# A change to a kernel

A Trainium2 kernel in raw Bass. Each change is traced through the code before it is run; then its result is given, and at the end why.

## The inputs

From the reference program:

~~~python
D_MODEL = 1024
BATCH = 1
SEQ = 512
DEPTH = 2
N_MEM = 256
HEAD_DIM = 64
ROPE_DIM = HEAD_DIM // 4
ROPE_THETA = 500000.0
RMS_EPS = 1e-6
N_TOK_HEADS = 12
N_MEM_HEADS = 4
MIX_WIDTH = (N_TOK_HEADS + N_MEM_HEADS) * HEAD_DIM
MEM_Q = N_MEM_HEADS * HEAD_DIM
D_FF = ((8 * D_MODEL // 3 + 255) // 256) * 256
Q_BLOCK = 128
DSA_KV_RANK = 128
DSA_NOPE = HEAD_DIM - ROPE_DIM
IDX_HEADS = 8
IDX_DIM = 64
DSA_TOPK_MAX = 256
DSA_COLS = [N_TOK_HEADS * HEAD_DIM, DSA_KV_RANK, ROPE_DIM,
            IDX_HEADS * IDX_DIM, IDX_DIM, IDX_HEADS, MEM_Q]
NSA_GROUPS = 2
NSA_HPG = N_TOK_HEADS // NSA_GROUPS
CMP_LEN = 32
CMP_STRIDE = 16
CMP_HIDDEN = 128
SLC_LEN = 64
SLC_TOP_MAX = 16
WIN = 512
NSA_Q_BLOCK = 64
FORCE_SCORE = 1e9
NSA_KV = NSA_GROUPS * HEAD_DIM
NSA_COLS = [N_TOK_HEADS * HEAD_DIM, NSA_KV, NSA_KV, NSA_KV, NSA_KV, NSA_KV, NSA_KV,
            N_TOK_HEADS * 3, MEM_Q]
N_A = (DEPTH + 1) // 2
N_B = DEPTH // 2
N_MIXERS = 2
N_GLA_LAYERS = (DEPTH + 1) // 2
def setup_inputs(seed=0):
    out = dict(first_inputs(seed))
    for name, value in second_inputs(seed + 1).items():
        if name != "x":
            out[name + "_2"] = value
    return out
def setup_inputs(seed=0):
    import zlib
    import numpy as np
    out = dict(_drawn_inputs(seed))
    spreads = {}
    factors = {'mem_norm': 8.0,
     'dsa_ckv_norm': 4.453,
     'nsa_cmp_pos_k': 64.0,
     'gla_b_gate_up_2': 8.0,
     'swa_sinks_2': 8.0,
     'ffn_norm': 3.913,
     'nsa_cmp_pos_v': 5.606,
     'nsa_cmp_k_w1': 4.038,
     'nsa_cmp_k_w2': 3.84}
    for name, (base, spread) in spreads.items():
        noise = np.random.default_rng([zlib.crc32(name.encode()), seed]).standard_normal(out[name].shape)
        drawn = base * np.exp(spread * noise) if base else spread * noise
        out[name] = __import__('jax').numpy.asarray(drawn.astype(out[name].dtype))
    for name, factor in factors.items():
        out[name] = (out[name] * factor).astype(out[name].dtype)
    return out
~~~

## The kernel

This version passes the check below. Parts that the changes do not touch are left out, as marked.

~~~python
from contextlib import ExitStack
import numpy as np
import concourse.bass as bass
from concourse import mybir
F32 = mybir.dt.float32
F32R = mybir.dt.float32r
BF16 = mybir.dt.bfloat16
I32 = mybir.dt.int32
ALU = mybir.AluOpType
ACT = mybir.ActivationFunctionType
AX = mybir.AxisListType
P = 128
SEQ, D, N_MEM, DEPTH = 512, 1024, 256, 2
KT = D // P
TT = SEQ // P
HD, ROPE = 64, 16
# ... lines 17 to 21 left out
N_CMP = (SEQ - 32) // 16 + 1
# ... lines 23 to 79 left out
JOB, CHUNK, SMALL = {}, {}, {}
_chunks = _small = 0
for _n, (_name, _c) in enumerate(JOBS):
    JOB[_name], CHUNK[_name], SMALL[_name] = _n, _chunks, _small
# ... lines 84 to 103 left out
UNITS = [("dsa", 48), ("mem0", 16), ("nsa0", 54), ("nsa1", 54), ("mem1", 16), ("swa0", 32), ("swa1", 32)]
UNIT0 = {n: sum(c for _, c in UNITS[:k]) for k, (n, _) in enumerate(UNITS)}
STAGED = {"dsa": 0, "mem0": 12, "nsa0": 16, "nsa1": 22, "mem1": 28, "swa0": 32, "swa1": 40}
PER_PAIR = {n: 18 if n.startswith("nsa") else 8 for n, _ in UNITS}
STREAMS = [[("dsa", 6, 0), ("mem0", 1, 0), ("mem0", 1, 1)],
           [("nsa0", 3, 0), ("nsa1", 3, 0), ("mem1", 1, 0), ("mem1", 1, 1)],
           [("swa0", 4, 0), ("swa1", 4, 0)]]
def attention_unit(kind, u):
    if kind.startswith("nsa"):
        hh, r = divmod(u, 9)
        return (hh, (r - 1) // 2, 1 + (r - 1) % 2) if r else (hh, 0, 0)
    return u // 4, u % 4, 1
def compressed(kind, u):
    return kind.startswith("nsa") and u % 9 == 0
def slot_of(kind, u):
    return u % (9 if kind.startswith("nsa") else 8)
# ... lines 120 to 125 stand in the diff
        per = PER_PAIR[kind]
        follow = passes[n + 1] if n + 1 < len(passes) else None
        if n == 0:
            begin(lambda u: (kind, pair, u, 0))
        if pairs > 1:
            with eng.Fori(0, pairs - 1) as i:
                pair_of_heads(per, lambda u: (kind, pair, u, i) if u < per else (kind, pair, u - per, i + 1))
        def at(u):
            if u < per:
                return kind, pair, u, pairs - 1
            return (follow[0], follow[2], u - per, 0) if follow else None
# ... lines 137 to 145 left out
def program(nc, A):
    with ExitStack() as ctx:
        def sb(name, shape, dt=F32, where=ctx):
            return where.enter_context(nc.sbuf_tensor(name, shape, dt))
        def sem(name):
            return ctx.enter_context(nc.semaphore(name))
# ... lines 152 to 186 left out
            act_hi = sb("act_hi", [P, FT, SEQ], F32R, s)
            act_lo = sb("act_lo", [P, FT, SEQ], F32R, s)
        with ExitStack() as s:
            q1 = sb("q1", [P, 6, SEQ], where=s)
            qmem1 = sb("qmem1", [P, 2, SEQ], where=s)
# ... lines 192 to 198 stand in the diff
            c_scale = sb("c_scale", [P, TT, 1], where=s)
            cmp_hk = sb("cmp_hk", [P, 2 * N_CMP], where=s)
            with ExitStack() as s2:
                cmp_hv = sb("cmp_hv", [P, 2, TT, 32], where=s2)
            nsa_mask = sb("nsa_mask", [P, SEQ], BF16, s)
# ... lines 204 to 212 left out
            with ExitStack() as s2:
                cmp_w1 = [sb(f"cmp_w1{c}", [P, CMP_PAIRS, P], where=s2) for c in "kv"]
                cmp_x = [sb(f"cmp_x{c}", [P, CMP_PAIRS, 2, N_CMP], where=s2) for c in "kv"]
            q_nsa = sb("q_nsa", [P, TOK_HEADS, SEQ], F32R, s)
            rstd_nsa = sb("rstd_nsa", [P, SEQ], where=s)
# ... lines 218 to 277 left out
        masks_b = sb("masks_b", [P, 2 * P + TT * 32], BF16)
        ident_b = sb("ident_b", [P, P], BF16)
# ... lines 280 to 300 left out
        q_plain, q_pos0 = diag, spare
        bank = [ctx.enter_context(nc.psum_tensor(f"bank{b}", [P, SEQ], F32)) for b in range(8)]
        score_bank, probT_bank, o_bank = bank[2:4] + bank[0:2], bank[4:6], bank[6:8]
# ... lines 304 to 324 left out
        evacuated = [sem(f"evacuated{b}") for b in range(2)]
# ... lines 326 to 337 left out
        ckv_normed, roped = sem("ckv_normed"), sem("roped")
# ... lines 339 to 341 left out
        q_staged, pos0_staged = sem("q_staged"), sem("pos0_staged")
        q_rounded, q_split, k_rounded, k_split = sem("q_rounded"), sem("q_split"), sem("k_rounded"), sem("k_split")
        scores_ready, max_ready, probs_ready = sem("scores_ready"), sem("max_ready"), sem("probs_ready")
# ... lines 345 to 366 left out
        def wait_evacuated(eng, name, later=0):
            n = JOB[name]
            eng.wait_ge(evacuated[n % 2], n // 2 + 1 + later)
# ... lines 370 to 375 left out
        def of(name):
            return bank[JOB[name] % 2]
# ... lines 378 to 407 left out
        def both_groups(raw, hi):
            for g in range(2):
                rows, others = slice(HD * g, HD * g + HD), slice(HD - HD * g, P - HD * g)
                for to in (rows, others):
                    yield raw[rows, :], hi[rows, g, :], hi[to, g, :], (to, g)
        def both_heads(kind, j, tile):
            q = split_queries(kind)[0]
            for hh in range(2):
                rows, others = slice(HD * hh, HD * hh + HD), slice(HD - HD * hh, P - HD * hh)
# ... lines 417 to 419 left out
        def _(sp):
            def load(t, per=0, i=0):
                if per or t >= RAW:
                    sp.wait_ge(lo_ready, t - RAW + 1 + per * i)
                src = A["weights"][t] if not per else \
                    A["weights"][bass.ds(i * per + t, 1)].rearrange("a p n -> p (a n)")
                sp.dma_start(w_raw[:, t % RAW, :], src).then_inc(raw_loaded[t % RAW], 16)
# ... lines 427 to 430 left out
            for dst, src in ((ident[:, :], A["ident"]), (masks[:, :], A["masks"]), (perm[:, :], A["perm"]), (rope_c[:, :], A["rope_c"]),
                             (rope_s[:, :], A["rope_s"])):
                sp.dma_start(dst, src).then_inc(consts_in, 16)
            load(2)
            sp.dma_start(memx[:, :, :], A["memT"]).then_inc(mem_in, 16)
            for dst, src in ((w_uk[:, :], A["w_uk"]), (w_uv[:, :], A["w_uv"]), (sinks[:, :], A["sinks"])):
                sp.dma_start(dst, src).then_inc(consts_in, 16)
# ... lines 438 to 445 left out
        def _(pool):
# ... lines 447 to 461 left out
            def stage(hh, kind, pair, u, i):
                rows = slice(HD * hh, HD * hh + HD)
                before = STAGED[kind] + 2 * pair + hh + 2 * i
                if not isinstance(before, int) or before:
                    pool.wait_ge(q_staged, before)
                if kind.startswith("mem"):
                    wait_evacuated(pool, f"q{kind}.{pair}")
# ... lines 469 to 478 stand in the diff
            def attention_begin(at):
                for hh in range(2):
                    stage(hh, *at(0))
            def add_sink(kind, pair, u, i):
                head, four = heads_before(kind, u), slice(slot_of(kind, u), slot_of(kind, u) + TT)
                pool.wait_ge(sink_ready, head + 1 + 2 * i)
                nc.gpsimd.tensor_tensor(oscale[:, four], psum_p[:, four], sinkexp[:, four], ALU.add).then_inc(sum_ready, 1)
            def pair_of_heads(per, at):
                for hh in range(2):
                    half = range(hh * per // 2, (hh + 1) * per // 2)
                    if at(0)[0].startswith("swa"):
                        add_sink(*at(half[0]))
                    if at(per):
                        kind, pair, u, i = at(half[-1])
                        pool.wait_ge(scores_ready, UNIT0[kind] + pair * per + u + 1 + per * i)
                        stage(hh, *at(per))
# ... lines 495 to 550 left out
        def _(pe):
            def bank_free(n, per=0, i=0):
                if per or n >= 2:
                    pe.wait_ge(evacuated[n % 2], n // 2 + per // 2 * i)
# ... lines 555 to 564 left out
            def filler(n, out):
                for _ in range(n):
                    nc.tensor.matmul(out[:, 0:3 * P], ident_b[:, :], masks_b[:, :], start=True, stop=True)
# ... lines 568 to 621 left out
            def sum_of(job, sources, n=SEQ, inverse=True, fill=0):
# ... lines 623 to 628 left out
                if inverse:
                    filler(fill, bank[4])
                    inverse_roots(job, n)
            def spread(out, by_token, tiles=TT):
                for a in range(tiles):
                    r = nc.tensor.matmul(out[:, a * P:(a + 1) * P], by_token[:, a:a + 1].to_broadcast([P, P]), ident[:, :], start=True, stop=True)
# ... lines 635 to 640 left out
            def sum_squares(name, n=SEQ):
                post = name in SUMMED
                if post:
                    filler(11, bank[4])
# ... lines 645 to 669 left out
            def scores(kind, pair, u, i):
                hh, qt, br = attention_unit(kind, u)
                per, o, l = PER_PAIR[kind], HD * hh, int(kind[3]) if kind[3:] else 0
                g = UNIT0[kind] + pair * per + u
                out = score_bank[bank_of(kind, u)]
                if u % (per // 2) == 0:
# ... lines 676 to 685 stand in the diff
                n = len(kts) * P
                if kind.startswith("mem"):
                    nc.tensor.matmul(out[:, 0:n], q_plain[o:o + HD, qt * P:(qt + 1) * P], k_mem[o:o + HD, l, pair, :],
                                     start=True, stop=True).then_inc(scores_ready, 1)
                    return
                q = staged(kind)[:, hh, qt * P:(qt + 1) * P]
                if kind == "dsa":
                    ks = [k[:, 0:n] for k in k_dsa]
                elif kind.startswith("swa"):
                    ks = [k[:, l, kts[0] * P:(qt + 1) * P] for k in k_swa]
                else:
# ... lines 697 to 703 stand in the diff
                g = UNIT0[kind] + pair * per + u
                pe.wait_ge(probs_ready, g + 3 + per * i)
                pe.wait_ge(probT_ready[g % 2], g // 2 + 1 + per // 2 * i)
                for n in range(1 if compressed(kind, u) else len(key_tiles(kind, qt, br))):
                    r = nc.tensor.transpose(probT_bank[g % 2][:, n * P:(n + 1) * P], prob[:, g % 2, n * P:(n + 1) * P], ident[:, :])
                r.then_inc(transposed, 1)
            def values(kind, pair, u, i):
                hh, qt, br = attention_unit(kind, u)
# ... lines 712 to 718 left out
                if compressed(kind, u):
# ... lines 720 to 723 left out
                for n, kt in enumerate(kts):
                    if kind == "dsa":
                        v = dsa_v[:, kt, :]
                    elif kind.startswith("mem"):
                        v = v_mem[:, l, kt, (2 * pair + hh) * HD:(2 * pair + hh + 1) * HD]
                    elif kind.startswith("swa"):
                        v = sv[:, kt, l * HD:(l + 1) * HD]
                    else:
                        v = v_nsa[:, kt, (br - 1) * P + l * HD:(br - 1) * P + (l + 1) * HD]
# ... lines 733 to 738 stand in the diff
                    scores(*at(u))
                filler({"dsa": 0, "nsa0": 3, "swa0": 13}[at(0)[0]], o_bank[1])
                for u in range(2):
                    transposes(*at(u))
# ... lines 743 to 749 left out
            def concat(prefix, kind, units):
                o_tok = output_of(kind)
                pe.wait_ge(o_done, 2 + units)
                for j in range(KT):
                    name = f"{prefix}.{j}"
                    if j >= 2:
                        filler(2, bank[2])
# ... lines 757 to 760 left out
            def up(prefix, tiles, norm):
                n0, t0 = JOB[f"{prefix}.0"], CHUNK[f"{prefix}.0"]
                def products(u, i=0):
                    bank_free(n0 + u, 4, i)
                    chunk_ready(t0 + u, 4, i)
                    out = bank[(n0 + u) % 2][:, :]
# ... lines 767 to 776 left out
            def up_late(prefix, tiles, norm):
                n0, t0 = JOB[f"{prefix}.0"], CHUNK[f"{prefix}.0"]
                def tile(u, i=0):
                    bank_free(n0 + u, 4, i)
                    chunk_ready(t0 + u, 4, i)
                    return bank[(n0 + u) % 2][:, :]
# ... lines 783 to 812 left out
            pe.sem_inc(transposed, 2)
            pe.sem_inc(pv_done, 2)
# ... lines 815 to 841 left out
            pe.wait_ge(roped, 1)
            to_tokens("widx", kx)
            turn("qidx3")
            def first_index_scores():
                pe.wait_ge(roped, 5)
                pe.wait_ge(kidx_copied, 1)
                index_scores(1)
            def scores_after_filler():
                filler(14, index_bank(4))
# ... lines 851 to 874 left out
            column_tile("q0.0")
            column_tile("q0.1")
            pe.wait_ge(idx_relu, 3 * IDX_HEADS)
            for j in range(2, 6):
                turn(f"q0.{j - 2}")
# ... lines 880 to 889 stand in the diff
                for name in ("q0.5", "qmem0.1"):
                    wait_evacuated(pe, name)
            attention_stream(pe, STREAMS[0], lambda at: attention_begin(at, banks_free), pair_of_heads)
            for l in range(DEPTH):
                if l == 1:
                    def hidden(c, name):
                        bank_free(JOB[name])
                        pe.wait_ge(cmp_built, 4 * (c + 1))
                        for p_ in range(CMP_PAIRS):
                            r = nc.tensor.matmul(of(name)[:, 0:2 * N_CMP], cmp_w1[c][:, p_, :],
# ... lines 900 to 908 left out
                    column_tile("q1.0")
                    rope("ks")
                    column_tile("q1.1")
                    hidden(0, "cmp_hk")
                    rope("kw")
                    column_tile("q1.2")
                    hidden(1, "cmp_hv")
                    column_tile("q1.3")
                    bank_free(JOB["cmp_k"])
                    wait_evacuated(pe, "cmp_hk")
                    nc.tensor.matmul(of("cmp_k")[:, 0:2 * N_CMP], cmp_w2k[:, :], cmp_hk[:, :], start=True, stop=True).then_inc(small_done, 1)
# ... lines 920 to 925 left out
                    rope("q1.0")
                    column_tile("q1.4")
                    rope("q1.1")
                    column_tile("q1.5")
                    rope("q1.2")
                    token_tiles("vsw.a", 0, (0, 1))
                    rope("q1.3")
                    token_tiles("vsw.b", 2, (2, 3))
                    rope("q1.4")
# ... lines 935 to 939 left out
                    pe.wait_ge(roped, len(ROPES))
# ... lines 941 to 943 left out
                    def banks_free():
                        for name in ("gatesT", "qmem1.1"):
                            wait_evacuated(pe, name)
# ... lines 947 to 1044 left out
            for l in range(DEPTH):
                if l == 1:
# ... lines 1047 to 1056 left out
                    def banks_free():
                        for j in (KT - 2, KT - 1):
                            wait_evacuated(pe, f"sq{j}")
# ... lines 1060 to 1071 left out
        def _(act):
            following = [0]
            def split(t, per=0, i=0):
# ... lines 1075 to 1077 left out
                nc.scalar.activation(w_hi[:, t % RING, :], w_raw[:, t % RAW, :], ACT.Copy).then_inc(hi_ready, 1)
# ... lines 1079 to 1082 left out
            def product(name, c=None):
                n = dict(JOBS)[name]
                if n:
                    split_ahead(CHUNK[name] + n - 1)
                wait_product(act, name)
            def move(name, out, src=None, func=ACT.Copy, **how):
                product(name)
                nc.scalar.activation(out, of(name)[:, 0:SEQ] if src is None else src, func, **how).then_inc(evacuated[JOB[name] % 2], 1)
            def square(k, name, src, n=SEQ, ready=None, later=0):
# ... lines 1092 to 1094 left out
                nc.scalar.activation(square_of(name, k, n), src, ACT.Square).then_inc(sq_done, 1)
            def deviation(job, n=SEQ, scale=1.0):
# ... lines 1097 to 1101 left out
                nc.scalar.activation(root[:, 0:n // P], of(job)[:, 0:n // P], ACT.Sqrt, scale=scale, bias=eps[:, 0:1]).then_inc(evacuated[JOB[job] % 2], 1)
# ... lines 1103 to 1110 left out
            def move_now(name, out, src=None, **how):
                wait_product(act, name)
                nc.scalar.activation(out, of(name)[:, 0:SEQ] if src is None else src, ACT.Copy, **how).then_inc(evacuated[JOB[name] % 2], 1)
# ... lines 1114 to 1141 left out
            def round_queries(kind, j, tile):
                for part, hi, _ in both_heads(kind, j, tile):
                    nc.scalar.activation(hi, part, ACT.Copy).then_inc(q_rounded, 1)
            def round_keys(raw, hi):
                for part, _, to, _ in both_groups(raw, hi):
                    nc.scalar.activation(to, part, ACT.Copy).then_inc(k_rounded, 1)
# ... lines 1148 to 1163 left out
            def move_transposed(kind, pair, u, i):
# ... lines 1165 to 1169 left out
                nc.scalar.activation(probT[:, g % 2, 0:n], probT_bank[g % 2][:, 0:n], ACT.Copy).then_inc(probT_ready[g % 2], 1)
# ... lines 1171 to 1182 left out
            def concat(prefix, n):
                hi, _ = concat_of(n)
                for j in range(KT):
                    name = f"{prefix}.{j}"
                    product(name)
                    nc.scalar.activation(hi[:, j, :], of(name)[:, :], ACT.Copy).then_inc(cat_rounded, 1)
# ... lines 1189 to 1197 left out
            def up_gated(l):
                t0 = CHUNK[f"up{l}.0"]
                def body(i, ahead):
                    for f in range(2):
# ... lines 1202 to 1207 left out
                        nc.scalar.activation(act_hi[:, bass.ds(2 * i + f, 1), :].rearrange("p a n -> p (a n)"), tmp[:, f, :], ACT.Copy).then_inc(act_rounded, 1)
                loop(t0, FT // 2, 4, body)
            def up_relu(l, half):
                t0, n0 = CHUNK[f"mup{l}{half}.0"], JOB[f"mup{l}{half}.0"]
                c0 = 2 * FT + HALF_FT * (2 * l + half)
                def body(i, ahead):
                    for f in range(4):
# ... lines 1215 to 1217 left out
                        nc.scalar.activation(sq[:, f % 2, :], bank[(n0 + f) % 2][:, :], ACT.Relu).then_inc(relu_done, 1)
                        act.wait_ge(act_made, c0 + f + 1 + 4 * i)
                        nc.scalar.activation(mact_hi[:, bass.ds(4 * i + f, 1), :].rearrange("p a n -> p (a n)"), tmp[:, f % 2, :], ACT.Copy).then_inc(act_rounded, 1)
                loop(t0, HALF_FT // 4, 4, body)
            def down(prefix, per_tile, step, name, src):
                t0, n0 = CHUNK[f"{prefix}.0"], JOB[f"{prefix}.0"]
                def body(i, ahead):
                    for j in range(step):
                        for c in range(per_tile):
                            ahead(j * per_tile + c)
                        act.wait_ge(evacuated[(n0 + j) % 2], (n0 + j) // 2 + 1 + step // 2 * i)
# ... lines 1229 to 1235 left out
                        if name == "final":
                            act.wait_ge(gained_sq_added, j + 1 + step * i)
                            nc.scalar.activation(tmp[:, j % 2, :], tile, ACT.Square,
                                                 scale=cols[:, bass.ds(GAINS.index("final") * KT + j + step * i, 1)]).then_inc(gained_sq_done, 1)
                loop(t0, KT // step, step * per_tile, body)
            act.sem_inc(probs_ready, 2)
            act.sem_inc(probT_ready[0], 1)
# ... lines 1243 to 1254 left out
            def memory_values(l):
# ... lines 1256 to 1260 left out
                r.then_inc(evacuated[JOB[name] % 2], 1)
            def ckv_root():
# ... lines 1263 to 1265 left out
                r.then_inc(evacuated[JOB["ckvsum"] % 2], 1)
# ... lines 1267 to 1290 left out
            act.wait_ge(roped, 1)
            nc.scalar.activation(kidx2[HD:P, :], kx[0:HD, :], ACT.Copy).then_inc(kidx_copied, 1)
# ... lines 1293 to 1300 left out
            nc.scalar.activation(ckv[:, :], of("ckv")[:, :], ACT.Copy).then_inc(act_step, 1)
            nc.scalar.activation(ckv_n[:, :], of("ckv")[:, :], ACT.Square).then_inc(evacuated[JOB["ckv"] % 2], 1)
# ... lines 1303 to 1317 left out
            for o in (0, HD):
                nc.scalar.activation(dsa_k[o:o + ROPE, :], kx[HD:HD + ROPE, :], ACT.Copy).then_inc(act_step, 1)
            act.wait_ge(act_step, 3)
            nc.scalar.activation(k_dsa[0][:, :], dsa_k[:, :], ACT.Copy).then_inc(k_rounded, 1)
# ... lines 1322 to 1324 left out
            def round_rotated0(j):
                act.wait_ge(roped, 6 + j)
                round_queries("dsa", j, q0[:, j, :])
            for j in range(6):
                move(f"q0.{j}", q0[:, j, :], scale=SCALE)
# ... lines 1330 to 1334 left out
            move("qmem0.1", qmem0[:, 1, :], scale=SCALE)
            round_rotated0(5)
            attention_stream(act, STREAMS[0], attention_begin, pair_of_heads)
            for l in range(DEPTH):
                if l == 1:
# ... lines 1340 to 1345 left out
                    move("ks", k_raw[:, 0, :])
# ... lines 1347 to 1349 left out
                    def round_rotated(j):
                        act.wait_ge(roped, 14 + j)
                        round_queries("nsa0", j, q1r[:, j % 2, :])
                    move("kw", k_raw[:, 1, :])
                    move("q1.0", q1[:, 0, :], scale=SCALE)
                    move("q1.1", q1[:, 1, :], scale=SCALE)
                    act.wait_ge(roped, 12)
                    round_keys(k_raw[:, 0, :], k_nsa[0][:, 0:2, :])
                    move("cmp_hk", cmp_hk[:, :], of("cmp_hk")[:, 0:2 * N_CMP], ACT.Gelu_apprx_tanh)
                    move("q1.2", q1[:, 2, :], scale=SCALE)
                    act.wait_ge(roped, 13)
                    round_keys(k_raw[:, 1, :], k_nsa[0][:, 2:4, :])
# ... lines 1362 to 1368 stand in the diff
                        r = nc.scalar.activation(v_cmp[rows, :, a * HD:(a + 1) * HD],
                                                 of("cmp_v")[rows, 0:2 * HD].rearrange("p (g n) -> p g n", g=2), ACT.Copy)
                    r.then_inc(evacuated[JOB["cmp_v"] % 2], 1)
                    for j in range(4, 6):
                        move(f"q1.{j}", q1[:, j, :], scale=SCALE)
                        round_rotated(j - 4)
                    act.wait_ge(inverse_ready, INVERSES.index("inv.attn1") + 1)
                    def values(name, first):
                        product(name)
# ... lines 1378 to 1380 left out
                        r.then_inc(evacuated[JOB[name] % 2], 1)
# ... lines 1382 to 1385 left out
                    move("gates", diag[:, :])
                    round_rotated(4)
                    move("qmem1.0", qmem1[:, 0, :], scale=SCALE)
                    round_rotated(5)
                    product("gatesT")
                    for a in range(TT):
                        r = nc.scalar.activation(gates[:, a, :], of("gatesT")[:, a * P:a * P + 3 * TOK_HEADS], ACT.Sigmoid, scale=inv_root[:, a:a + 1])
                    r.then_inc(evacuated[JOB["gatesT"] % 2], 1)
                    move("qmem1.1", qmem1[:, 1, :], scale=SCALE)
# ... lines 1395 to 1406 left out
            move("glr", glr[:, :])
# ... lines 1408 to 1425 left out
            def gla_values(h, part):
# ... lines 1427 to 1431 left out
                r.then_inc(evacuated[JOB[name] % 2], 1)
# ... lines 1433 to 1443 left out
            for stage, h in GLA_STAGES:
# ... lines 1445 to 1451 left out
                elif stage == "outputs":
                    for j in range(2):
# ... lines 1454 to 1457 left out
                        nc.scalar.activation(g_o[j][:, h, :], of(name)[:, :], ACT.Copy).then_inc(act_step, 1)
                        nc.scalar.activation(sq[:, j, :], of(name)[:, :], ACT.Square).then_inc(evacuated[JOB[name] % 2], 1)
                elif stage == "sum":
                    deviation(f"gosum{h}", scale=float(KT // 2))
                elif stage == "split":
                    wait_product(act, "go3.1")
                    for j in range(2):
                        act.wait_ge(go_made, 2 * h + j + 1)
                        nc.scalar.activation(gla_hi[:, 2 * h + j, :], gsilu[:, 2 * h + j, :], ACT.Copy).then_inc(go_rounded, 1)
# ... lines 1467 to 1506 left out
        def _(dve):
# ... lines 1508 to 1520 left out
            def roots_on_diagonal(job, n=SEQ):
                a = n // P
                if job[4:] in ROOTED:
                    wait_product(dve, job)
                    nc.vector.tensor_tensor(inv_root[:, :], of(job)[:, 0:TT], eps_out[:, :], ALU.add).then_inc(evacuated[JOB[job] % 2], 1)
# ... lines 1526 to 1541 left out
            def release(job):
                dve.sem_inc(evacuated[JOB[inverse_of(job)] % 2], 1)
            def rope(name, tables=(rope_c, rope_s)):
                raw, out, t = rope_tile(name)
                wait_evacuated(dve, name)
                if ROPES.index(name):
                    dve.wait_ge(roped, ROPES.index(name))
                nc.vector.tensor_tensor(t[:, 0, :], raw, tables[0][:, :], ALU.mult).then_inc(dve_step, 1)
                steps[0] += 1
                if name in TURNED:
                    dve.wait_ge(turned, TURNED.index(name) + 1)
                    step(nc.vector.tensor_tensor(turned_bank(name)[:, :], turned_bank(name)[:, :], tables[1][:, :], ALU.mult))
                    nc.vector.tensor_tensor(out, t[:, 0, :], turned_bank(name)[:, :], ALU.add).then_inc(roped, 1)
                    return
                else:
                    job = f"rope.{name}"
                    wait_product(dve, job)
                    nc.vector.tensor_tensor(t[:, 1, :], of(job)[:, :], tables[1][:, :], ALU.mult).then_inc(evacuated[JOB[job] % 2], 1)
                    dve.wait_ge(dve_step, steps[0])
                    wait_evacuated(dve, job)
                nc.vector.tensor_tensor(out, t[:, 0, :], t[:, 1, :], ALU.add).then_inc(roped, 1)
# ... lines 1563 to 1584 left out
                    nc.vector.tensor_tensor(lo[to, g, :], part, rounded.bitcast(F32), ALU.subtract).then_inc(k_split, 1)
            def masked_minimum(src, mask, least, s4):
                dve.sem_inc(masking, 1)
                nc.vector.tensor_tensor_reduce(src, src, mask, -1.0, least, ALU.add, ALU.min, nmax[:, s4:s4 + 1]).then_inc(max_ready, 1)
            def maximum(kind, pair, u, i):
# ... lines 1590 to 1598 stand in the diff
                    nc.vector.tensor_scalar(c_max[:, :, 0], c_max[:, :, 0], NEG / 10, None, ALU.max).then_inc(rawmax_ready, 1)
                    dve.wait_ge(rawmax_ready, r0 + 2 + 4 * i)
                    nc.vector.tensor_tensor(c_shift[:, :, :], src, c_max[:, :, :].to_broadcast([P, TT, 32]), ALU.subtract).then_inc(max_ready, 1)
                    return
                n = P * len(key_tiles(kind, qt, br))
                src = score_bank[bank_of(kind, u)][:, 0:n]
                if kind.startswith("swa"):
                    head = 8 * group + u // 4 + 2 * i
                    least = sink_now[:, u // TT % 2:u // TT % 2 + 1]
                    if u % TT == 0:
                        nc.vector.tensor_copy(least, nsinks[:, bass.ds(head, 1)]).then_inc(sink_held, 1)
                        dve.wait_ge(sink_held, heads_before(kind, u) + 1 + 2 * i)
                    masked_minimum(src, masks_b[:, 2 * P - n:2 * P], least, s4)
                    if u % TT == TT - 1:
                        four = slice(s4 - TT + 1, s4 + 1)
                        dve.wait_ge(max_ready, g + 1 + per * i)
                        nc.vector.tensor_scalar(sink_shift[:, four], nmax[:, four], sinks[:, bass.ds(head, 1)], None, ALU.add).then_inc(sink_shifted, 1)
                elif kind.startswith("mem"):
                    nc.vector.tensor_reduce(nmax[:, s4:s4 + 1], src, AX.X, ALU.max, negate=True).then_inc(max_ready, 1)
                else:
                    masked_minimum(src, dsa_mask[:, qt, 0:n] if kind == "dsa" else nsa_mask[:, SEQ - n:SEQ], 3e38, s4)
            def move_transposed(kind, pair, u, i):
                _, qt, br = attention_unit(kind, u)
                per = PER_PAIR[kind]
                g, n = UNIT0[kind] + pair * per + u, P if compressed(kind, u) else P * len(key_tiles(kind, qt, br))
# ... lines 1624 to 1626 left out
            def output(kind, pair, u, i):
                hh, qt, br = attention_unit(kind, u)
                per, o_tok, group = PER_PAIR[kind], output_of(kind), int(kind[3]) if kind[3:] else 0
                g, s4 = UNIT0[kind] + pair * per + u, slot_of(kind, u)
                nsa, swa = kind.startswith("nsa"), kind.startswith("swa")
                out = o_bank[g // TT % 2] if swa else o_bank[g % 2]
                if kind.startswith("mem"):
                    c = (TOK_HEADS + 2 * pair + hh) * HD
                    of_head = slice(c, c + HD)
                else:
                    of_head = bass.ds(((6 if nsa else 8) * group + hh) * HD + P * i, HD)
                gate, gate2 = (bass.ds((6 * group + hh) * 3 + br + 6 * i, n) for n in (1, 2))
                r1 = g if g < UNIT0["nsa0"] else g - (UNIT0["mem1"] - UNIT0["nsa0"])
                if compressed(kind, u):
# ... lines 1641 to 1649 left out
                    nc.vector.tensor_tensor(o_tok[:, :, of_head], out[:, 0:TT * HD].rearrange("p (a n) -> p a n", a=TT),
                                            c_scale[:, :, :].to_broadcast([P, TT, HD]), ALU.mult).then_inc(o_done, 1)
                    return
                if swa:
# ... lines 1654 to 1658 left out
                    if u % TT == TT - 1:
                        dve.wait_ge(rinv_ready, UNIT0["swa0"] - (UNIT0["mem1"] - UNIT0["nsa0"]) + head + 1 + 2 * i)
# ... lines 1661 to 1697 left out
            def concat(prefix, n):
                hi, lo = concat_of(n)
                for j in range(KT):
                    name = f"{prefix}.{j}"
                    dve.wait_ge(cat_rounded, KT * n + j + 1)
                    nc.vector.tensor_tensor(lo[:, j, :], of(name)[:, :], hi[:, j, :].bitcast(F32), ALU.subtract).then_inc(evacuated[JOB[name] % 2], 1)
# ... lines 1704 to 1712 left out
            def up_gated(l):
                n0, t0 = JOB[f"up{l}.0"], CHUNK[f"up{l}.0"]
                with dve.Fori(0, FT // 2) as i:
                    for f in range(2):
# ... lines 1717 to 1719 left out
                        nc.vector.tensor_tensor(sq[:, f, :], bank[b % 2][:, :], rstd_late[:, :], ALU.mult).then_inc(gate_normed, 1)
                        dve.wait_ge(gate_normed, c + 1 + 2 * i)
                        dve.sem_inc(evacuated[b % 2], 1)
                        dve.wait_ge(chunks_used, t0 + 2 * f + 2 + 4 * i)
                        nc.vector.tensor_tensor(tmp[:, f, :], bank[(b + 1) % 2][:, :], rstd_late[:, :], ALU.mult).then_inc(up_normed, 1)
                        dve.wait_ge(up_normed, c + 1 + 2 * i)
                        dve.sem_inc(evacuated[(b + 1) % 2], 1)
# ... lines 1727 to 1732 left out
            def up_relu(l, half):
                n0, t0 = JOB[f"mup{l}{half}.0"], CHUNK[f"mup{l}{half}.0"]
                c0, r0 = 2 * FT + HALF_FT * (2 * l + half), HALF_FT * (2 * l + half)
                with dve.Fori(0, HALF_FT // 4) as i:
                    for f in range(4):
                        b = n0 + f
                        dve.wait_ge(relu_done, r0 + f + 1 + 4 * i)
                        nc.vector.tensor_tensor(tmp[:, f % 2, :], sq[:, f % 2, :], bank[b % 2][:, :], ALU.mult).then_inc(act_made, 1)
                        dve.wait_ge(act_made, c0 + f + 1 + 4 * i)
                        dve.sem_inc(evacuated[b % 2], 1)
# ... lines 1743 to 1746 left out
            def down(prefix, per_tile, step_, name, dst, add):
# ... lines 1748 to 1751 left out
                with dve.Fori(0, KT // step_) as i:
                    for j in range(step_):
# ... lines 1754 to 1757 left out
                        ins.then_inc(evacuated[(n0 + j) % 2], 1)
# ... lines 1759 to 1770 left out
            dve.sem_inc(o_done, 2)
            dve.sem_inc(probT_ready[1], 1)
# ... lines 1773 to 1781 left out
            nc.vector.tensor_copy(masks_b[:, :], masks[:, :]).then_inc(consts_made, 1)
# ... lines 1783 to 1805 left out
            def index_sums():
                tile = score[0][:, :]
                for h in range(IDX_HEADS):
                    dve.wait_ge(idx_relu, h + 1)
                    step(nc.vector.scalar_tensor_tensor(tile, index_bank(h)[:, 0:2 * P], widx[:, 1, h:h + 1], tile, ALU.mult, ALU.add))
                    dve.sem_inc(idx_summed, 1)
# ... lines 1812 to 1828 left out
            nc.vector.scalar_tensor_tensor(ckv_n[:, :], ckv[:, :], col("ckv"), of("ckvinv")[:, :], ALU.mult, ALU.mult).then_inc(
                evacuated[JOB["ckvinv"] % 2], 1)
            wait_evacuated(dve, "ckvinv")
            dve.sem_inc(ckv_normed, 1)
# ... lines 1833 to 1845 left out
            dve.wait_ge(roped, 11)
            dve.wait_ge(dsa_masked, TT)
            attention_stream(dve, STREAMS[0], begin_then_rests, pair_of_heads)
            for l in range(DEPTH):
                if l == 1:
                    inverse_late("attn1", rstd_nsa)
                    def compressed_input(name, c):
                        wait_product(dve, name)
                        nc.vector.tensor_tensor(tmp[:, c, :], of(name)[:, :], rstd_nsa[:, :], ALU.mult).then_inc(evacuated[JOB[name] % 2], 1)
                    def windows(name, c):
                        wait_evacuated(dve, name)
                        for g in range(2):
                            rows = slice(HD * g, HD * g + HD)
                            for half in range(2):
                                tok = tmp[rows, c, half:half + 16 * (N_CMP - 1) + 2 * (CMP_PAIRS - 1) + 1]
                                out = cmp_x[c][HD * half:HD * half + HD, :, g, :]
                                pos = cmp_pos[c][rows, half, :].unsqueeze(2).to_broadcast([HD, CMP_PAIRS, N_CMP])
                                win = bass.AP(tok.tensor, tok.offset, [tok.ap[0], [2, CMP_PAIRS], [16, N_CMP]])
                                nc.vector.tensor_tensor(out, win, pos, ALU.add).then_inc(cmp_built, 1)
                    compressed_input("kc", 0)
# ... lines 1866 to 1871 stand in the diff
                    dve.wait_ge(cmp_in, 96)
                    windows("kc", 0)
                    compressed_input("vc", 1)
                    windows("vc", 1)
                    for w, name in enumerate(("ks", "kw")):
                        rope(name)
                        rest_of_both(1 + 4 * w, k_raw[:, w, :], k_nsa[0][:, 2 * w:2 * w + 2, :], k_nsa[1][:, 2 * w:2 * w + 2, :])
                    for j in range(6):
                        rope(f"q1.{j}")
                        if j:
                            rest_of_queries("nsa0", j - 1, q1r[:, (j - 1) % 2, :])
                    rest_of_queries("nsa0", 5, q1r[:, 5 % 2, :])
                    wait_product(dve, "cmp_v")
                    step(nc.vector.memset(nsa_mask[:, 0:SEQ - P], 0.0))
                    step(nc.vector.tensor_copy(nsa_mask[:, SEQ - P:SEQ], masks_b[:, P:2 * P]))
                    wait_evacuated(dve, "gatesT")
                    dve.wait_ge(roped, len(ROPES))
                    attention_stream(dve, STREAMS[1], attention_begin, pair_of_heads)
                if l == 0:
                    of_final, of_next = (slice(GAINS.index(n) * KT, (GAINS.index(n) + 1) * KT) for n in ("final", "mixpre0"))
# ... lines 1892 to 1895 left out
                for j in range(KT):
                    name = f"wo{l}.{j}"
                    wait_product(dve, name)
                    nc.vector.tensor_tensor(x[:, j, :], x[:, j, :], of(name)[:, :], ALU.add).then_inc(evacuated[JOB[name] % 2], 1)
# ... lines 1900 to 1907 left out
            dve.sem_inc(inverse_ready, 1)
# ... lines 1909 to 1941 left out
            def gla_scores(h):
                name = f"gatt{h}"
                wait_product(dve, name)
                nc.vector.copy_predicated(attT[:, h % 2, :, :], gla_mask[:, :].unsqueeze(1).to_broadcast([P, TT, P]),
                                          of(name)[:, :].rearrange("p (a n) -> p a n", a=TT)).then_inc(evacuated[JOB[name] % 2], 1)
# ... lines 1947 to 1966 left out
            def gate_normed_by_root(h):
                name = f"gg{h}"
                wait_product(dve, name)
                nc.vector.tensor_tensor(gsilu[:, h, :], of(name)[:, :], rstd_late[:, :], ALU.mult).then_inc(evacuated[JOB[name] % 2], 1)
# ... lines 1971 to 1988 left out
            for l in range(DEPTH):
                if l == 1:
# ... lines 1991 to 1994 left out
                    def projected(name, n, out, bias, *scale):
                        wait_product(dve, name)
                        nc.vector.tensor_tensor(out, of(name)[:, :], rstd_late[:, :], ALU.mult).then_inc(evacuated[JOB[name] % 2], 1)
# ... lines 1998 to 2013 left out
                for j in range(KT):
# ... lines 2015 to 2020 left out
                    ins.then_inc(evacuated[JOB[name] % 2], 1)
# ... lines 2022 to 2134 left out
        for name, src in (("attn", "attn_norm"), ("ffn", "ffn_norm"), ("mem", "mem_norm"), ("mixpre", "ln_mix_pre_2"),
                          ("mixpost", "ln_mix_post_2"), ("mlppre", "ln_mlp_pre_2"), ("mlppost", "ln_mlp_post_2")):
# ... lines 2137 to 2158 left out
def build(nc, arrays):
    A = {n[3:]: nc.dram_tensor(n, a.shape, mybir.dt.from_np(a.dtype), kind="ExternalInput").ap() for n, a in arrays.items()}
    A["out"] = nc.dram_tensor("out", (KT, P, SEQ), F32, kind="ExternalOutput").ap()
# ... lines 2162 to 2170 left out
~~~

## The check

Each version is built for the chip and then run in the instruction-level simulator with its race detector on. The run must end, and the outputs must be finite and agree with the reference within bounds. A version can fail by a data race, a semaphore race, a deadlock, NaN or inf, wrong values, a read of memory that it has not written, or a refusal by the build. The simulator fills memory that was never written with NaN and refuses most reads of bytes that still belong to an earlier tile.

## Change 1, to the kernel above

~~~diff
--- before.py
+++ after.py
@@ -120,6 +120,8 @@
 def moved_by_vector(kind, u):
     return not kind.startswith(("nsa", "swa")) and u % 4 == 1
 def bank_of(kind, u):
+    if compressed(kind, u):
+        return 3
     return u % (3 if kind.startswith("nsa") else 4)
 def attention_stream(eng, passes, begin, pair_of_heads):
     for n, (kind, pairs, pair) in enumerate(passes):
@@ -192,7 +194,7 @@
             k_nsa = [sb(f"k_nsa_{part}", [P, 4, SEQ], F32R, s) for part in ("hi", "lo")]
             v_nsa = sb("v_nsa", [P, TT, 2 * P], where=s)
             gates = sb("gates", [P, TT, 3 * TOK_HEADS], where=s)
-            k_cmp = sb("k_cmp", [P, 2 * N_CMP], where=s)
+            k_cmp = sb("k_cmp", [P, 2, 64], where=s)
             v_cmp = sb("v_cmp", [P, 2, TT * HD + TT], where=s)
             c_max = sb("c_max", [P, TT, 1], where=s)
             c_shift = sb("c_shift", [P, TT, 32], where=s)
@@ -469,10 +471,10 @@
                     source, rstd = (qmem0, rstd_dsa) if kind == "mem0" else (qmem1, rstd_nsa)
                     nc.gpsimd.tensor_tensor(q_plain[rows, :], source[rows, pair, :], rstd[rows, :], ALU.mult).then_inc(q_staged, 1)
                     return
-                if kind.startswith("nsa"):
-                    src = q1[rows, bass.ds(i + 3 * int(kind[3]), 1), :].rearrange("p a n -> p (a n)")
-                    nc.gpsimd.tensor_tensor(q_pos0[rows, :], src, rstd_nsa[rows, :], ALU.mult).then_inc(pos0_staged, 1)
-                    pool.wait_ge(pos0_staged, 6 * int(kind[3]) + hh + 1 + 2 * i)
+                if kind.startswith("nsa") and hh == 0:
+                    src = q1[:, bass.ds(i + 3 * int(kind[3]), 1), :].rearrange("p a n -> p (a n)")
+                    nc.gpsimd.tensor_tensor(q_pos0[:, :], src, rstd_nsa[:, :], ALU.mult).then_inc(pos0_staged, 1)
+                    pool.wait_ge(pos0_staged, 3 * int(kind[3]) + 1 + i)
                 q, head, _ = split_queries(kind)
                 src = q[:, bass.ds(head + hh + 2 * i, 1), :].rearrange("p a n -> p (a n)")
                 nc.gpsimd.tensor_copy(staged(kind)[:, hh, :], src).then_inc(q_staged, 1)
@@ -676,10 +678,12 @@
                     pe.wait_ge(q_staged, STAGED[kind] + 2 * pair + hh + 1 + 2 * i)
                 pe.wait_ge(probs_ready, g - kind.startswith("swa") + per * i)
                 if compressed(kind, u):
-                    nc.tensor.matmul(out[:, 0:P], ident_b[:, :], masks_b[:, 2 * P:3 * P], start=True, stop=False)
+                    if hh:
+                        return
+                    of_blocks = masks_b[:, 2 * P:3 * P].rearrange("p (a c) -> p a c", a=TT).unsqueeze(2).to_broadcast([P, TT, 2, 32])
+                    nc.tensor.matmul(out[:, 0:2 * P], ident_b[:, :], of_blocks, start=True, stop=False)
                     for a in range(TT):
-                        r = nc.tensor.matmul(out[:, 32 * a:32 * a + N_CMP], q_pos0[o:o + HD, a * P:(a + 1) * P],
-                                             k_cmp[o:o + HD, l * N_CMP:(l + 1) * N_CMP], start=False, stop=a == TT - 1)
+                        r = nc.tensor.matmul(out[:, 64 * a:64 * a + 64], q_pos0[:, a * P:(a + 1) * P], k_cmp[:, l, :], start=False, stop=a == TT - 1)
                     r.then_inc(scores_ready, 1)
                     return
                 kts = key_tiles(kind, qt, br)
@@ -697,7 +701,7 @@
                     ks = [k[:, 2 * (br - 1) + l, 0:n] for k in k_nsa]
                 for part, k in enumerate(ks):
                     r = nc.tensor.matmul(out[:, 0:n], q, k, start=part == 0, stop=part == 1)
-                r.then_inc(scores_ready, 1)
+                r.then_inc(scores_ready, 2 if kind.startswith("nsa") and u == 10 else 1)
             def transposes(kind, pair, u, i):
                 _, qt, br = attention_unit(kind, u)
                 per = PER_PAIR[kind]
@@ -733,6 +737,8 @@
                     r = nc.tensor.matmul(output_place(kind, u, g), probT[:, g % 2, n * P:(n + 1) * P], v, start=n == 0, stop=n == len(kts) - 1)
                 r.then_inc(pv_done, 1)
             def attention_begin(at, banks_free=None):
+                if at(0)[0] == "nsa0":
+                    banks_free()
                 for u in range(4):
                     if u == 2 and banks_free:
                         banks_free()
@@ -880,10 +886,11 @@
                 column_tile(f"q0.{j}")
             turn("q0.4")
             around("qmem0.1", {2: lambda: turn("q0.5")})
+            pe.wait_ge(roped, 6)
+            filler(24, bank[2])
             pe.wait_ge(roped, 11)
             for name in ("dsa_v", "mv1"):
                 wait_evacuated(pe, name)
-            filler(20, bank[7])
             pe.wait_ge(mem_scaled, DEPTH)
             pe.wait_ge(k_split, 1)
             def banks_free():
@@ -1362,7 +1369,12 @@
                     hidden = of("cmp_hv")[:, 0:2 * N_CMP].rearrange("p (g c) -> p g c", g=2)
                     move("cmp_hv", cmp_hv[:, :, :, 0:N_CMP], hidden.unsqueeze(2).to_broadcast([P, 2, TT, N_CMP]), ACT.Gelu_apprx_tanh)
                     move("q1.3", q1[:, 3, :], scale=SCALE)
-                    move("cmp_k", k_cmp[:, :], of("cmp_k")[:, 0:2 * N_CMP])
+                    product("cmp_k")
+                    for hh in range(2):
+                        rows = slice(HD * hh, HD * hh + HD)
+                        r = nc.scalar.activation(k_cmp[rows, :, 32 * hh:32 * hh + N_CMP],
+                                                 of("cmp_k")[rows, 0:2 * N_CMP].rearrange("p (g c) -> p g c", g=2), ACT.Copy)
+                    r.then_inc(evacuated[JOB["cmp_k"] % 2], 1)
                     product("cmp_v")
                     for a in range(TT):
                         rows = slice(32 * a, 32 * a + 32)
@@ -1590,9 +1602,9 @@
                 _, qt, br = attention_unit(kind, u)
                 per, group = PER_PAIR[kind], int(kind[3]) if kind[3:] else 0
                 g, s4 = UNIT0[kind] + pair * per + u, slot_of(kind, u)
-                dve.wait_ge(scores_ready, g + 1 + per * i)
+                dve.wait_ge(scores_ready, g + 1 - (kind.startswith("nsa") and u == 9) + per * i)
                 if compressed(kind, u):
-                    src = score_bank[bank_of(kind, u)][:, 0:P].rearrange("p (a c) -> p a c", a=TT)
+                    src = score_bank[bank_of(kind, u)][:, 0:2 * P].rearrange("p (a h c) -> p a h c", a=TT, h=2)[:, :, u // 9, :]
                     r0 = 2 * (6 * group + u // 9)
                     nc.vector.tensor_reduce(c_max[:, :, 0], src, AX.X, ALU.max).then_inc(rawmax_ready, 1)
                     dve.wait_ge(rawmax_ready, r0 + 1 + 4 * i)
@@ -1866,6 +1878,7 @@
                     for table in (rope_c, rope_s):
                         step(nc.vector.tensor_tensor(table[:, :], table[:, :], rstd_nsa[:, :], ALU.mult))
                     nc.vector.memset(cmp_hv[:, :, :, N_CMP:32], 0.0)
+                    nc.vector.memset(k_cmp[:, :, :], 0.0)
                     step(nc.vector.memset(v_cmp[:, :, :], 0.0))
                     for a in range(TT):
                         nc.vector.memset(v_cmp[32 * a:32 * a + 32, :, TT * HD + a:TT * HD + a + 1], 1.0)
~~~

### Trace

1. Hunks in order.
- `bank_of`: compressed units go to score index 3, which is `bank[1]`.
- `k_cmp` grows from [P, 62] to [P, 2, 64], adding 66 fp32 or 264 bytes.
- Pool `stage`: one 128-row write of `q_pos0` at hh 0, and new `pos0_staged` counts.
- PE `scores`: unit 0 computes both heads in 256 columns, and unit 9 returns early.
- `scores_ready` rises by 2 at unit 10.
- `attention_begin`: an extra `banks_free()` for nsa0.
- The filler before DSA attention moves from `bank[7]` to `bank[2]`, behind `roped` 6.
- ACT writes `k_cmp` in two blocks.
- DVE `maximum`: new wait and new `src` view.
- DVE memset of `k_cmp`.

2. Score banks. `score_bank = bank[2:4] + bank[0:2]`, so indices 0, 1, 2, 3 are banks 2, 3, 0, 1. NSA units 0 to 17 now use indices 3,1,2,0,1,2,0,1,2,3,1,2,0,1,2,0,1,2. Non-compressed units keep their old places. PE waits `probs_ready >= g` with a seed of 2, so units up to g-3 are finished. Unit 3 reuses index 0; unit 12 does too, after unit 6. Every reuse distance is at least three.

3. Is the pair result in `bank[1]` kept until unit 9 reads it? Between units 0 and 9 no NSA unit has index 3, and the printed attention fillers go to `o_bank[1]`, which is `bank[7]`. The next write is unit 0 of the following pair, g+18. It needs probabilities through g+15, hence unit 9's, and these follow `max_ready` of the `c_shift` subtraction, the last read of the bank. For mem1, unit 3 uses index 3 much later still. The result survives.

4. First use of `bank[1]`. It was a projection bank. `banks_free` waits for `gatesT` and `qmem1.1`, the last jobs named before the stream, and now runs before u = 0. ACT evacuates both without needing a score, so the earlier wait makes no cycle. The line that passes the function for STREAMS[1] is left out; the function is defined right before it. `roped` is at `len(ROPES)` already, so rotation jobs are finished.

5. Semaphore `scores_ready`, relative to a pair's base. Unit 0 gives 1, unit 8 gives 9, unit 9 gives nothing, unit 10 gives 11, unit 17 gives 18. DVE unit 9 waits 9+1-1 = 9, met after unit 8. DVE unit 10 waits 11. Pool waits use `half[-1]`, so 9 and 18. The middle pair adds 18 to each, and the third ends at 54, the unit count of nsa0. nsa1 starts from the correct base, as does mem1. Nobody printed waits for 10.

6. Could the missing increment at unit 9 stall PE? Unit 10 waits `probs_ready >= 10`, meaning units through 7; unit 11 through 8; unit 12 through 9. Unit 9's maximum needs only 9, so its probability does not depend on unit 10. The `q_staged` wait for hh 1 stands before the early return and still protects unit 10. No cycle forms.

7. Is the amount 2 legal on a matmul? The Trainium skill's overview lists compute semaphores as incrementing by 1, against 16 for DMA. The printed kernel uses `pe.sem_inc(transposed, 2)`, but that is a standalone increment. The printed code cannot settle whether an engine-attached 2 is refused; it stays a small build risk. All increments of this semaphore shown come from PE, in order, and the PSUM page's TensorE rule says matmuls complete in program order.

8. Pool staging. Only hh 0 increments `pos0_staged`: nsa0 gives 1, 2, 3 and nsa1 gives 4, 5, 6. The wait is `3 * group + 1 + i`: 1, 2, 3, then 4, 5, 6. It precedes the hh 0 `q_staged` increment, which PE unit 0 requires. Overwrite: the next pair's stage(0) waits for unit 8's scores, while the only reader of `q_pos0` is unit 0. Before, rows 64 to 127 were needed at unit 9; that read is gone. Both row halves of `q1` come from one ACT instruction per tile, so the wider source is equally ready.

9. Score arithmetic. `k_cmp[0:64, l, 0:31]` holds head 0's keys, `k_cmp[64:128, l, 32:63]` head 1's, and the rest must be zero. A K = 128 product yields head 0 in columns 64a to 64a+30 and head 1 in 64a+32 to 64a+62. The mask product places the same 32 columns in both halves of each a: 4 × 2 × 32 = 256, matching `out[:, 0:2 * P]`. Three free dimensions fit an operand pattern, and 256 fp32 is 1 KiB of one bank. Its `start=True` clears the bits and sets those of 256 columns; the four later products add. Column 31 becomes mask plus 0. The DVE view [P, 4, 2, 32] indexed by `u // 9` gives [P, 4, 32], as `c_shift` needs.

10. Who initialises `k_cmp`? DVE memsets it before `step(memset(v_cmp))`, then issues `windows("kc", 0)`, which raises `cmp_built`. PE's hidden product waits for that; the `cmp_hk` evacuation and the `cmp_k` product follow, and ACT writes only after `product("cmp_k")`. Does the missing increment on the memset matter? The next DVE instruction is signalled and awaited by `step`, and the PSUM page calls the VectorE queue strict FIFO. ACT's second block carries the evacuation increment; PE reads `k_cmp` after the later `gatesT` evacuation. Both blocks keep rows and PSUM source aligned. The memset lies beside those of `cmp_hv` and `v_cmp`; the neighbouring allocation `v_cmp` is cleared at the same point. The total allocation is not printed; growth is 264 bytes.

11. Filler into `bank[2]`. Which rotation still occupies that bank? `round_rotated0(j)` waits `roped` 6 + j, so 6 means q0.0 is rotated and 11 means q0.5. The definition of `turned_bank` is left out. Six q0 tiles and six banks 2 to 7 would place q0.0 in `bank[2]`, consistent with the older filler on `bank[7]` after 11. Nothing printed places q0.4 or q0.5 in `bank[2]`; the race is an unproved possibility. Index scores are past `idx_relu` 3 * 8. Later score writes are on the same PE queue.

12. Weighing: the riskiest new access is unit 9's late read of `bank[1]`, closed by `bank_of` keeping other NSA units away and `pe.wait_ge(probs_ready, g ...)` before the next pair. Residual risks are the unseen `turned_bank`, the increment of 2 and the unseen space total. No certain fault follows from the printed lines, so the forecast is a pass.

Verdict before the run: it passes the check (chance of passing: 82 in 100).

### Result

The version passed the check. It also gave the right result on a Trainium2 chip.

## Why change 1 passed

A near version failed with a semaphore race:

~~~text
SemaphoreRace: PE (I-3475) increments semaphore 164:scores_ready from 73 to 74 and is not ordered after DVE (I-14202)'s wait for it >= 72, which can be met by PE (I-3441) (incremented it to 72) and also by this update: on hardware the wait may pass after either.
~~~

From that version to this one:

~~~diff
--- before.py
+++ after.py
@@ -680,5 +680,4 @@
                 if compressed(kind, u):
                     if hh:
-                        pe.sem_inc(scores_ready, 1)
                         return
                     of_blocks = masks_b[:, 2 * P:3 * P].rearrange("p (a c) -> p a c", a=TT).unsqueeze(2).to_broadcast([P, TT, 2, 32])
@@ -703,5 +702,5 @@
                 for part, k in enumerate(ks):
                     r = nc.tensor.matmul(out[:, 0:n], q, k, start=part == 0, stop=part == 1)
-                r.then_inc(scores_ready, 1)
+                r.then_inc(scores_ready, 2 if kind.startswith("nsa") and u == 10 else 1)
             def transposes(kind, pair, u, i):
                 _, qt, br = attention_unit(kind, u)
@@ -1604,5 +1603,5 @@
                 per, group = PER_PAIR[kind], int(kind[3]) if kind[3:] else 0
                 g, s4 = UNIT0[kind] + pair * per + u, slot_of(kind, u)
-                dve.wait_ge(scores_ready, g + 1 + per * i)
+                dve.wait_ge(scores_ready, g + 1 - (kind.startswith("nsa") and u == 9) + per * i)
                 if compressed(kind, u):
                     src = score_bank[bank_of(kind, u)][:, 0:2 * P].rearrange("p (a h c) -> p a h c", a=TT, h=2)[:, :, u // 9, :]
~~~

The easiest place to break is the count of `scores_ready` once unit 9 of each pair issues no matmul. Taking nsa0's first pair, `UNIT0` is 64, so unit 9 has g = 73. The near version kept the count with `pe.sem_inc(scores_ready, 1)` before the early return. That is the message's step from 73 to 74. DVE's wait for 72 belongs to unit 7, g = 71. Before unit 9, PE has waited only for `probs_ready` at 73, which with the seed of 2 covers units through 6. Unit 7's matmul may therefore still be running when the bare increment fires, and the wait for 72 can be met by it.

The deciding rule is the PSUM skill page's: a sequencer instruction waits for earlier engine work to be dispatched, not completed, while an increment attached to a matmul fires on its completion, and matmuls complete in program order. Here unit 10's final matmul carries both counts, `2 if kind.startswith("nsa") and u == 10 else 1`, moving 73 to 75. Unit 9's wait drops to 73, already met by unit 8, whose completion implies unit 0's. There is no cycle: unit 10 needs probabilities only through unit 7. The two-head result stays in `bank[1]`, because `bank_of` gives index 3 to compressed units alone within NSA.

The trace in hindsight. The forecast was right. Steps 5 and 6 decided it: the relative counts 9, 9 and 11 recompute correctly, and unit 10 depends only on units through 7. Step 7 supplied matmul completion order, though it did not say that a standalone increment in unit 9 would be unsafe. Step 10 leaned on the unprinted body of `step`. Step 11 guessed the mapping in the unprinted `turned_bank`, and the space total was also unseen. The result settles that the build takes an attached increment of 2 and that the allocation fits; the checker found no race in the `bank[2]` filler, and the chip run gave the right result.

To carry over. When a change removes an engine instruction that carried a semaphore count and later waits still include that count, check that it is not supplied by a standalone increment that is ordered neither after the waits it could meet nor after the increments those waits count; where a later engine instruction's completion carries it, check that the waits in between are lowered without forming a cycle.
